# A change to a kernel

A Trainium2 kernel in Tile. Each change is traced through the code before it is run; then its result is given, and at the end why.

## The inputs

From the reference program:

~~~python
D_MODEL = 2048
BATCH = 1
SEQ = 256
DEPTH = 2
CHUNK = 64
Q_BLOCK = 128
HEAD_DIM = 128
EPS = 1e-6
A_HEADS = 6
A_DIM = A_HEADS * HEAD_DIM
B_HEADS = 6
B_Q_LORA = 512
B_KV_LORA = 256
B_NOPE = 128
B_ROPE = 64
B_V = 128
B_DIM = B_HEADS * B_V
ROPE_THETA = 10000.0
C_HEADS = 4
C_QK = 64
C_V = 2 * C_QK
C_DIM = C_HEADS * C_V
REL_BUCKETS = 32
REL_MAX_DIST = 128
D_MIX = A_DIM + B_DIM + C_DIM
IN_SIZES = (A_DIM, A_DIM, A_DIM, A_HEADS, A_DIM,
            B_Q_LORA, B_KV_LORA, B_ROPE, B_DIM,
            2 * C_HEADS * C_QK, 2 * C_HEADS * C_QK, C_DIM, C_DIM)
IN_OFFSETS = tuple(int(v) for v in np.cumsum(IN_SIZES)[:-1])
N_IN = int(sum(IN_SIZES))
kernel_name = "hybrid_fox_mla_diff_stream_encoder"
_drawn_inputs = setup_inputs
def setup_inputs(seed: int = 0) -> dict:
    key = jax.random.key(seed)
    ks = jax.random.split(key, 20)
    nrm = lambda k, shape, s: jax.random.normal(k, shape, jnp.float32) * s
    return {
        "x": nrm(ks[0], (BATCH, SEQ, D_MODEL), 1.0),
        "norm_g": 1.0 + nrm(ks[1], (DEPTH, D_MODEL), 0.02),
        "w_in": nrm(ks[2], (DEPTH, D_MODEL, N_IN), D_MODEL ** -0.5),
        "b_forget": jax.random.uniform(ks[3], (DEPTH, A_HEADS), jnp.float32, 1.0, 4.0),
        "mla_q_norm_g": 1.0 + nrm(ks[4], (DEPTH, B_Q_LORA), 0.02),
        "w_uq": nrm(ks[5], (DEPTH, B_Q_LORA, B_HEADS * (B_NOPE + B_ROPE)), B_Q_LORA ** -0.5),
        "mla_kv_norm_g": 1.0 + nrm(ks[6], (DEPTH, B_KV_LORA), 0.02),
        "w_ukv": nrm(ks[7], (DEPTH, B_KV_LORA, B_HEADS * (B_NOPE + B_V)), B_KV_LORA ** -0.5),
        "lambda_q1": nrm(ks[8], (DEPTH, C_QK), 0.1),
        "lambda_k1": nrm(ks[9], (DEPTH, C_QK), 0.1),
        "lambda_q2": nrm(ks[10], (DEPTH, C_QK), 0.1),
        "lambda_k2": nrm(ks[11], (DEPTH, C_QK), 0.1),
        "diff_subln_g": 1.0 + nrm(ks[12], (DEPTH, C_V), 0.02),
        "rel_bias": nrm(ks[13], (REL_BUCKETS, C_HEADS), 0.5),
        "w_out": nrm(ks[14], (DEPTH, D_MIX, D_MODEL), D_MIX ** -0.5),
        "final_norm_g": 1.0 + nrm(ks[15], (D_MODEL,), 0.02),
    }
def setup_inputs(seed=0):
    import zlib
    import numpy as np
    out = dict(_drawn_inputs(seed))
    spreads = {}
    factors = {'norm_g': 3.759,
     'mla_q_norm_g': 8.0,
     'mla_kv_norm_g': 8.0,
     'lambda_q1': 5.182,
     'lambda_k1': 2.682,
     'lambda_q2': 3.393,
     'lambda_k2': 4.754,
     'diff_subln_g': 8.0,
     'final_norm_g': 2.745}
    for name, (base, spread) in spreads.items():
        noise = np.random.default_rng([zlib.crc32(name.encode()), seed]).standard_normal(out[name].shape)
        drawn = base * np.exp(spread * noise) if base else spread * noise
        out[name] = __import__('jax').numpy.asarray(drawn.astype(out[name].dtype))
    for name, factor in factors.items():
        out[name] = (out[name] * factor).astype(out[name].dtype)
    return out
~~~

## The kernel

This version passes the check below.

~~~python
import math
from contextlib import ExitStack
import numpy as np
import concourse.bass as bass
import concourse.tile as tile
from concourse import mybir
from concourse._compat import with_exitstack
F32 = mybir.dt.float32
F32R = mybir.dt.float32r
I32 = mybir.dt.int32
AF = mybir.ActivationFunctionType
ALU = mybir.AluOpType
P = 128
D = 2048
S = 256
L = 2
KC = D // P
EPS = 1e-6
NA, NB, NC = 6, 6, 4
QL, KVL, ROPE = 512, 256, 64
SCALE_A = 1.0 / math.sqrt(128)
SCALE_B = 1.0 / math.sqrt(192)
SCALE_C = 1.0 / math.sqrt(64)
BIG = 1.0e30
FLT_BIG = 3.0e38
LAM_INIT = [0.8 - 0.6 * math.exp(-0.3 * l) for l in range(L)]
OFF = {}
_o = 0
for _n, _s in (("aq", 768), ("ak", 768), ("av", 768), ("af", 6), ("ag", 768), ("cq", QL), ("ckv", KVL),
               ("kr", ROPE), ("bg", 768), ("dq", 512), ("dk", 512), ("dv", 512), ("dg", 512)):
    OFF[_n] = _o
    _o += _s
NAT = {"n0": 384 + 6 + ROPE, "n1": 384, "n2": 512}
def layer_slots():
    t = ["n0"]
    t += [f"cq{i}" for i in range(4)] + [f"ckv{i}" for i in range(2)]
    for h in range(3):
        t += [f"aq{h}", f"ak{h}", f"ag{h}"]
    t += ["n1"]
    for h in range(3, 6):
        t += [f"aq{h}", f"ak{h}"] + ([f"ag{h}"] if h < 5 else ["n2", "ag5", "uqr"])
    for h in range(4):
        t += [f"dq{h}", f"dk{h}"] + ([f"dg{h}"] if h < 1 else [])
    for h in range(6):
        t += [f"uqk{h}"] + ([f"uv{h}"] if h % 2 == 0 else []) + [f"bg{h}"]
    t += ["dg1", "dg2", "dg3"]
    t += [f"wo{i}" for i in range(KC)]
    return t
def parts_of(name):
    if name in NAT:
        return [2 * NAT[name]] * 8
    if name == "uqr":
        return [2 * 384] * 2
    if name.startswith("uqk"):
        return [768]
    if name.startswith("uv"):
        return [512]
    return [1024] * 2
SLOTS = [(l, n) for l in range(L) for n in layer_slots()]
PARTS = []
_off = 0
for _l, _n in SLOTS:
    for _w in parts_of(_n):
        PARTS.append((_off, _w))
        _off += P * _w
WTOT = _off
MAXW = max(w for _, w in PARTS)
MIXED = [("a", h) for h in range(6)] + [("d", 0)] + [("b", h) for h in range(4)] + [
    ("d", 1), ("d", 2), ("b", 4), ("b", 5), ("d", 3)]
BLK = ((0, slice(0, 128)), (1, slice(128, 384)))
G0, GF, GQ, GKV, GS, NCOL = 0, 32, 48, 56, 60, 62
CMA, CMB, CID, CTR, CCO, CSI, NCST = 0, 128, 384, 512, 768, 896, 1024
@with_exitstack
def trunk(ctx: ExitStack, tc: tile.TileContext, xT, ws, cols, rows, relw, csts, oneh, out):
    nc = tc.nc
    PSUM = bass.MemoryType.PSUM
    const = ctx.enter_context(tc.tile_pool(name="const", bufs=1))
    wp = ctx.enter_context(tc.tile_pool(name="wp", bufs=1))
    ap_ = ctx.enter_context(tc.tile_pool(name="act", bufs=1))
    tp = ctx.enter_context(tc.tile_pool(name="tmp", bufs=2))
    dr = ctx.enter_context(tc.tile_pool(name="dr", bufs=1, space=bass.MemoryType.DRAM))
    pj = ctx.enter_context(tc.tile_pool(name="pj", bufs=3, space=PSUM))
    pss = ctx.enter_context(tc.tile_pool(name="pss", bufs=2, space=PSUM))
    pst = ctx.enter_context(tc.tile_pool(name="pst", bufs=1, space=PSUM))
    pso = ctx.enter_context(tc.tile_pool(name="pso", bufs=1, space=PSUM))
    psm = ctx.enter_context(tc.tile_pool(name="psm", bufs=1, space=PSUM))
    ctx.enter_context(tc.manual_schedule())
    V, A, G, T = nc.vector, nc.scalar, nc.gpsimd, nc.tensor
    RB, HB = 4, 5
    raw_t, half_t = {}, {}
    st = {"load": 0, "split": 0}
    def load_to(r):
        while st["load"] <= min(r, len(PARTS) - 1):
            i = st["load"]
            off, w = PARTS[i]
            t = wp.tile([P, MAXW], F32, tag="raw", name=f"raw{i}", bufs=RB)
            src = ws[off:off + P * w].rearrange("(p f) -> p f", p=P)
            n = 2 if i == 0 else 1
            for j in range(n):
                if i < 8:
                    load_start(i, j, n)
                c = slice(j * w // n, (j + 1) * w // n)
                nc.sync.dma_start(out=t[:, c], in_=src[:, c])
            raw_t[i] = t
            st["load"] += 1
    def split_to(j):
        while st["split"] <= min(j, len(PARTS) - 1):
            i = st["split"]
            w = PARTS[i][1]
            load_to(i)
            hi = wp.tile([P, MAXW], F32R, tag="whi", name=f"whi{i}", bufs=HB)
            lo = wp.tile([P, MAXW], F32R, tag="wlo", name=f"wlo{i}", bufs=HB)
            src = raw_t.pop(i)[:, :w]
            n = 2 if i == 0 else 1
            for j in range(n):
                if i < 8:
                    split_start(i, j, n)
                c = slice(j * w // n, (j + 1) * w // n)
                A.activation(hi[:, c], src[:, c], AF.Copy)
                V.tensor_tensor(out=lo[:, c], in0=src[:, c], in1=hi[:, c].bitcast(F32), op=ALU.subtract)
            half_t[i] = (hi, lo)
            load_to(i + RB)
            st["split"] += 1
    x0 = []
    def load_start(i, j, n):
        if i % 2 == 0 and j == 0:
            x0.append(ap_.tile([P, 4, S], F32, tag="v", name=f"x0_{i // 2}", bufs=3))
        c = slice(2 * (i % 2) + j, 2 * (i % 2) + j + 2 // n)
        nc.sync.dma_start(out=x0[-1][:, c, :], in_=xT[i // 2].rearrange("p (c t) -> p c t", c=4)[:, c, :])
    def split_start(i, j, n):
        for c in range(2 * i + j, 2 * i + j + 2 // n):
            xc = x0[i // 2][:, c % 4, :]
            X_now.chunk_hi(c, xc)
            X_now.chunk_lo(c, xc)
            X_now.square(c, xc, G, c % 2 == 1)
        if i == 3:
            G.dma_start(out=cst, in_=csts)
            G.dma_start(out=rowt, in_=rows[:, :2 * NA].to_broadcast([P, 2 * NA]))
        elif i == 7:
            G.dma_start(out=relt, in_=relw)
            G.dma_start(out=onet, in_=oneh)
    clock = [0]
    tasks = []
    def later(dt, fn):
        tasks.append((clock[0] + dt, fn))
    def tick(most=3):
        clock[0] += 1
        done = 0
        i = 0
        while i < len(tasks) and done < most:
            if tasks[i][0] <= clock[0]:
                fn = tasks.pop(i)[1]
                fn()
                done += 1
            else:
                i += 1
    nexth = [0]
    def take():
        j = nexth[0]
        nexth[0] += 1
        split_to(j)
        return half_t.pop(j)
    def after():
        split_to(nexth[0] - 1 + HB - 1)
        tick()
    colt = const.tile([P, NCOL], F32, name="colt")
    cst = const.tile([P, NCST], F32, name="cst")
    rowt = const.tile([P, 2 * NA], F32, name="rowt")
    relt = const.tile([32, NC], F32, name="relt")
    onet = ap_.tile([32, 512], F32, tag="rb", name="onet")
    lamc = const.tile([P, L], F32, name="lamc")
    A.dma_start(out=colt, in_=cols)
    epst = const.tile([P, 1], F32, name="epst")
    V.memset(epst, EPS)
    warm = tp.tile([P, 1], F32, tag="nm0", name="warm")
    V.memset(warm, 0.0)
    A.activation(warm, warm, AF.Exp)
    maskA, maskB = cst[:, CMA:CMA + 128], cst[:, CMB:CMB + 256]
    ident, tri = cst[:, CID:CID + P], cst[:, CTR:CTR + 256]
    ones = cst[:, CTR + 128:CTR + 256]
    one = cst[:, CTR + 128:CTR + 129]
    cosF = cst[:, CCO:CCO + 128].rearrange("p (q e) -> p q e", q=2)
    sinF = cst[:, CSI:CSI + 128].rearrange("p (q e) -> p q e", q=2)
    x1d = dr.tile([KC // 4, P, 1024], F32, name="x1d")
    cumd = dr.tile([NA, S], F32, name="cumd")
    reld = dr.tile([NC, P, 512], F32, name="reld")
    def load_x(l, g, eng):
        t = ap_.tile([P, 4, S], F32, tag="v", name=f"xg{l}_{g}", bufs=3)
        src = xT[g] if l == 0 else x1d[g]
        eng.dma_start(out=t, in_=src.rearrange("p (c t) -> p c t", c=4))
        return t
    def newton(y, u, v):
        V.scalar_tensor_tensor(out=u, in0=y, scalar=-0.5, in1=y, op0=ALU.mult, op1=ALU.mult)
        V.tensor_tensor(out=u, in0=u, in1=v, op=ALU.mult)
        V.scalar_tensor_tensor(out=y, in0=u, scalar=1.5, in1=y, op0=ALU.add, op1=ALU.mult)
    def rsqrt(v, n, name, eng=V):
        y = tp.tile([P, n], F32, tag="rsy", name=f"y_{name}")
        u = tp.tile([P, n], F32, tag="rsu", name=f"u_{name}")
        V.tensor_scalar(out=y.bitcast(I32), in0=v.bitcast(I32), scalar1=-0.5, scalar2=1597463007.0,
                        op0=ALU.mult, op1=ALU.add)
        for _ in range(3 if eng is V else 0):
            newton(y, u, v)
        for _ in range(0 if eng is V else 3):
            eng.tensor_tensor(out=u, in0=y, in1=y, op=ALU.mult)
            eng.tensor_tensor(out=u, in0=u, in1=v, op=ALU.mult)
            eng.tensor_scalar(out=u, in0=u, scalar1=-0.5, scalar2=1.5, op0=ALU.mult, op1=ALU.add)
            eng.tensor_tensor(out=y, in0=y, in1=u, op=ALU.mult)
        return y
    class X:
        def __init__(self, l):
            self.l = l
            self.h = ap_.tile([P, KC, 2, S], F32R, tag="h", name=f"h{l}")
            self.sq = ap_.tile([P, S], F32, tag="sqx", name=f"sqx{l}")
        def square(self, c, xc, eng, act=False):
            if c == 0:
                eng.tensor_tensor(out=self.sq, in0=xc, in1=xc, op=ALU.mult)
            else:
                t = tp.tile([P, S], F32, tag="sqt", name=f"sqt{self.l}_{c}")
                if act:
                    A.activation(t, xc, AF.Square)
                else:
                    eng.tensor_tensor(out=t, in0=xc, in1=xc, op=ALU.mult)
                eng.tensor_tensor(out=self.sq, in0=self.sq, in1=t, op=ALU.add)
        def chunk_hi(self, c, xc):
            A.activation(self.h[:, c, 0, :], xc, AF.Copy, scale=self.g(c))
        def chunk_lo(self, c, xc):
            V.scalar_tensor_tensor(out=self.h[:, c, 1, :], in0=xc, scalar=self.g(c),
                                   in1=self.h[:, c, 0, :].bitcast(F32), op0=ALU.mult, op1=ALU.subtract)
        def g(self, c):
            return colt[:, G0 + 16 * self.l + c:G0 + 16 * self.l + c + 1]
    def sums(dst, sq):
        for q in range(2):
            T.matmul(dst[:, q:q + 1], lhsT=sq[:, q * P:(q + 1) * P], rhs=one, start=True, stop=True)
    def spread(dst, col):
        n = col.shape[1]
        for q in range(n):
            T.matmul(dst[:, q * P:(q + 1) * P], lhsT=col[:, q:q + 1].to_broadcast([P, P]), rhs=ident,
                     start=True, stop=True)
    X_now = X(0)
    load_to(RB - 1)
    def rel_task():
        p = psm.tile([P, 512], F32, tag="psm", name="ps_rel")
        T.matmul(p[:NC, :], lhsT=relt, rhs=onet, start=True, stop=True)
        t = ap_.tile([NC, 512], F32, tag="v", name="relrow", bufs=3)
        A.activation(t, p[:NC, :], AF.Copy, scale=-1.0)
        G.dma_start(out=reld, in_=t.unsqueeze(1).to_broadcast([NC, P, 512]))
    def lam_task():
        lamt = ap_.tile([P, 2 * 4 * 64], F32, tag="v", name="lamt", bufs=3)
        G.dma_start(out=lamt, in_=rows[:, 2 * NA:].to_broadcast([P, 2 * 4 * 64]))
        later(4, lambda: lam_go(lamt))
    def lam_go(lamt):
        lv = lamt.rearrange("p (l k e) -> p l k e", l=L, k=4)
        for l in range(L):
            pr = tp.tile([P, 2, 64], F32, tag="junk", name=f"lampr{l}", bufs=1)
            V.tensor_tensor(out=pr[:, 0, :], in0=lv[:, l, 0, :], in1=lv[:, l, 1, :], op=ALU.mult)
            V.tensor_tensor(out=pr[:, 1, :], in0=lv[:, l, 2, :], in1=lv[:, l, 3, :], op=ALU.mult)
            sm = tp.tile([P, 2], F32, tag="lamsm", name=f"lamsm{l}", bufs=1)
            V.reduce_sum(out=sm, in_=pr, axis=mybir.AxisListType.X)
            A.activation(sm, sm, AF.Exp)
            V.tensor_tensor(out=lamc[:, l:l + 1], in0=sm[:, 0:1], in1=sm[:, 1:2], op=ALU.subtract)
            V.tensor_scalar(out=lamc[:, l:l + 1], in0=lamc[:, l:l + 1], scalar1=LAM_INIT[l], scalar2=None,
                            op0=ALU.add)
    class Layer:
        def __init__(self, l, x):
            self.l, self.x = l, x
            self.n = f"L{l}"
            self.m = ap_.tile([P, KC, 2, S], F32R, tag="m2", name=f"m{l}")
            self.mixed = set()
            self.v, self.qk, self.bias, self.sg, self.ct = {}, {}, {}, {}, {}
        def stat(self):
            p = psm.tile([P, 512], F32, tag="psm", name=f"ps_st{self.n}")
            sums(p, self.x.sq)
            v = tp.tile([P, 2], F32, tag="rsv", name=f"v_x{self.n}")
            V.tensor_scalar(out=v, in0=p[:, 0:2], scalar1=1.0 / D, scalar2=EPS, op0=ALU.mult, op1=ALU.add)
            y = rsqrt(v, 2, f"x{self.n}")
            self.rs = ap_.tile([P, 2], F32, tag="rs", name=f"rs{self.n}")
            V.tensor_copy(out=self.rs, in_=y)
            self.rsb = ap_.tile([P, S], F32, tag="rsb", name=f"rsb{self.n}")
            def go():
                p2 = psm.tile([P, 512], F32, tag="psm", name=f"ps_sp{self.n}")
                spread(p2, self.rs)
                V.tensor_copy(out=self.rsb, in_=p2[:, :S])
            return go
        def feat(self, ps, k0, n, hi, lo, wcol, src, wide=True):
            act, kc = src
            for i in range(n):
                k = k0 + i
                w = slice(wcol + i * P, wcol + (i + 1) * P)
                first, last = k == 0, k == kc - 1
                if wide:
                    T.matmul(ps, lhsT=hi[:, w], rhs=act[:, k, :, :].rearrange("p s t -> p (s t)"), start=first,
                             stop=False)
                    T.matmul(ps[:, S:], lhsT=lo[:, w], rhs=act[:, k, 0, :], start=False, stop=last)
                else:
                    T.matmul(ps, lhsT=hi[:, w], rhs=act[:, k, 0, :], start=first, stop=False)
                    T.matmul(ps, lhsT=hi[:, w], rhs=act[:, k, 1, :], start=False, stop=False)
                    T.matmul(ps, lhsT=lo[:, w], rhs=act[:, k, 0, :], start=False, stop=last)
        def natural(self, pq, k0, n, hi, lo, width, src):
            act, kc = src
            for i in range(n):
                k = k0 + i
                w = slice(i * width, (i + 1) * width)
                for q in pq:
                    t = slice(q * P, (q + 1) * P)
                    T.matmul(pq[q][:, :width], lhsT=act[:, k, 0, t], rhs=hi[:, w], start=(k == 0), stop=False)
                    T.matmul(pq[q][:, :width], lhsT=act[:, k, 0, t], rhs=lo[:, w], start=False, stop=False)
                    T.matmul(pq[q][:, :width], lhsT=act[:, k, 1, t], rhs=hi[:, w], start=False, stop=(k == kc - 1))
        def run(self, name):
            src = (self.x.h, KC)
            if name in NAT:
                w = NAT[name]
                pool, tag = (pss, "pss") if name == "n0" else (pj, "pj")
                pq = {q: pool.tile([P, 512], F32, tag=tag, name=f"pj{self.n}{name}_{q}") for q in range(2)}
                for j in range(8):
                    hi, lo = take()
                    self.natural(pq, 2 * j, 2, hi, lo, w, src)
                    after()
                if name == "n0":
                    later(4, lambda: self.post_n0(pq))
                else:
                    getattr(self, "post_" + name)(pq)
            elif name == "uqr":
                pq = {q: pj.tile([P, 512], F32, tag="pj", name=f"pj{self.n}{name}_{q}") for q in range(2)}
                for j in range(2):
                    hi, lo = take()
                    self.natural(pq, 2 * j, 2, hi, lo, 384, self.cqs)
                    after()
                self.post_uqr(pq)
            elif name.startswith("uqk"):
                h = int(name[3:])
                hi, lo = take()
                ps = pj.tile([P, 512], F32, tag="pj", name=f"pj{self.n}uq{h}")
                self.feat(ps[:, :S], 0, 4, hi, lo, 0, self.cqs, False)
                self.feat(ps[:, S:], 0, 2, hi, lo, 512, self.ckvs, False)
                after()
                self.qk["b", h] = qk = ap_.tile([P, 2 * S], F32, tag="qk", name=f"qk{self.n}b{h}", bufs=2)
                V.tensor_tensor(out=qk, in0=ps, in1=self.rb, op=ALU.mult)
                later(1, lambda: self.split("b", h, 2))
            elif name.startswith("uv"):
                h = int(name[2:])
                hi, lo = take()
                ps = pj.tile([P, 512], F32, tag="pj", name=f"pj{self.n}uv{h}")
                for q in range(2):
                    self.natural({q: ps[:, q * S:(q + 1) * S]}, 0, 2, hi, lo, 2 * P, self.ckvs)
                after()
                t = ap_.tile([P, 2, 2 * P], F32, tag="v", name=f"v{self.n}b{h}", bufs=3)
                for q in range(2):
                    A.activation(t[:, q, :], ps[:, q * S:(q + 1) * S], AF.Copy, scale=self.rkv[:, q:q + 1])
                self.v["b", h], self.v["b", h + 1] = (t, 0), (t, 1)
            else:
                ps = pj.tile([P, 512], F32, tag="pj", name=f"pj{self.n}{name}")
                wo = name.startswith("wo")
                if wo:
                    src = (self.m, KC)
                wide = (self.l, name) != (L - 1, f"wo{KC - 1}")
                for j in range(2):
                    while wo and not self.mixed.issuperset(range(8 * j + 8)):
                        tick(4)
                    hi, lo = take()
                    self.feat(ps if wide else ps[:, :S], 8 * j, 8, hi, lo, 0, src, wide)
                    after()
                kind = name.rstrip("0123456789")
                getattr(self, "post_" + kind)(int(name[len(kind):]), ps)
        def whole(self, ps):
            t = tp.tile([P, S], F32, tag="half", name=f"t{self.n}{ps.name}")
            A.activation(t, ps[:, S:], AF.Copy)
            V.tensor_tensor(out=t, in0=ps[:, :S], in1=t, op=ALU.add)
            return t
        def post_v(self, pq, grp, h0, n, rs):
            t = ap_.tile([P, 2, n * P], F32, tag="v", name=f"v{self.n}{grp}{h0}", bufs=3)
            for q in range(2):
                A.activation(t[:, q, :], pq[q][:, :n * P], AF.Copy, scale=rs[:, q:q + 1])
            for i in range(n):
                self.v[grp, h0 + i] = (t, i)
        def post_n0(self, pq):
            n, l = self.n, self.l
            z = tp.tile([P, 2, NA], F32, tag="fz", name=f"fz{n}", bufs=1)
            for q in range(2):
                V.scalar_tensor_tensor(out=z[:, q, :], in0=pq[q][:, 384:390], scalar=self.rs[:, q:q + 1],
                                       in1=rowt[:, NA * l:NA * (l + 1)], op0=ALU.mult, op1=ALU.add)
            kx = tp.tile([P, 2, ROPE], F32, tag="gt", name=f"kx{n}", bufs=1)
            self.post_v(pq, "a", 0, 3, self.rs)
            for q in range(2):
                A.activation(kx[:, q, :], pq[q][:, 390:454], AF.Copy, scale=self.rs[:, q:q + 1])
            e = tp.tile([P, 2, NA], F32, tag="fe", name=f"fe{n}", bufs=1)
            lf = tp.tile([P, 2, NA], F32, tag="lf", name=f"lf{n}", bufs=1)
            V.scalar_tensor_tensor(out=e, in0=z, scalar=-1.0, in1=z, op0=ALU.mult, op1=ALU.max)
            def logs():
                A.activation(e, e, AF.Exp, scale=-1.0)
                A.activation(e, e, AF.Ln, bias=1.0)
                later(1, lambda: V.scalar_tensor_tensor(out=lf, in0=z, scalar=0.0, in1=e, op0=ALU.min,
                                                        op1=ALU.subtract))
                later(3, cums)
            kp = tp.tile([P, 2, 192], F32, tag="qb", name=f"kp{n}", bufs=1)
            G.memset(kp, 0.0)
            b = tp.tile([P, 2, ROPE], F32, tag="junk", name=f"kb{n}", bufs=1)
            G.tensor_tensor(out=b[:, :, 0:32], in0=kx[:, :, 32:64], in1=sinF[:, :, 0:32], op=ALU.mult)
            G.tensor_tensor(out=b[:, :, 32:64], in0=kx[:, :, 0:32], in1=sinF[:, :, 32:64], op=ALU.mult)
            G.tensor_tensor(out=kx, in0=kx, in1=cosF, op=ALU.mult)
            G.tensor_tensor(out=kp[:, :, 64:128], in0=kx, in1=b, op=ALU.add)
            def cums():
                p = psm.tile([P, 512], F32, tag="psm", name=f"ps_cum{n}")
                T.matmul(p[:NA, 0:S], lhsT=lf[:, 0, :], rhs=tri, start=True, stop=False)
                T.matmul(p[:NA, P:S], lhsT=lf[:, 1, :], rhs=tri[:, 0:P], start=False, stop=True)
                c = tp.tile([NA, S], F32, tag="m", name=f"cumr{n}")
                V.tensor_copy(out=c, in_=p[:NA, 0:S])
                G.dma_start(out=cumd, in_=c)
                self.cum_rows(0)
                later(2, cumq)
            def cumq():
                p = psm.tile([P, 512], F32, tag="psm", name=f"ps_cuq{n}")
                T.matmul(p[:, 0:NA], lhsT=tri[:, 0:P], rhs=lf[:, 0, :], start=True, stop=True)
                T.matmul(p[:, NA:2 * NA], lhsT=ones, rhs=lf[:, 0, :], start=True, stop=False)
                T.matmul(p[:, NA:2 * NA], lhsT=tri[:, 0:P], rhs=lf[:, 1, :], start=False, stop=True)
                self.cumq = ap_.tile([P, 2, NA], F32, tag="cumq", name=f"cumq{n}")
                V.tensor_copy(out=self.cumq.rearrange("p q h -> p (q h)"), in_=p[:, 0:2 * NA])
            def keyT():
                p = psm.tile([P, 512], F32, tag="psm", name=f"ps_krT{n}")
                for q in range(2):
                    T.transpose(p[:, q * P:(q + 1) * P], kp[:, q, 64:192], ident)
                    T.transpose(p[:, S + q * P:S + (q + 1) * P], kp[:, q, 0:128], ident)
                p = p.rearrange("p (a t) -> p a t", a=2)
                self.krT = ap_.tile([P, 2, P], F32, tag="krT", name=f"krT{n}")
                self.krh = ap_.tile([P, 2, S], F32R, tag="krh", name=f"krh{n}")
                self.krl = ap_.tile([P, 2, S], F32R, tag="krl", name=f"krl{n}")
                A.activation(self.krT, p[:, :, 0:P], AF.Copy)
                A.activation(self.krh, p, AF.Copy)
                V.tensor_tensor(out=self.krl, in0=p, in1=self.krh.bitcast(F32), op=ALU.subtract)
            later(2, logs)
            later(6, keyT)
        def cum_rows(self, h):
            self.cumb = ap_.tile([P, 3, S], F32, tag="big", name=f"cumb{self.n}{h}")
            G.dma_start(out=self.cumb, in_=cumd[h:h + 3].unsqueeze(0).to_broadcast([P, 3, S]))
        def post_n1(self, pq):
            self.post_v(pq, "a", 3, 3, self.rs)
        def post_n2(self, pq):
            self.post_v(pq, "d", 0, 4, self.rs)
        def post_q(self, grp, h, ps, scale):
            self.qk[grp, h] = qk = ap_.tile([P, 2 * S], F32, tag="qk", name=f"qk{self.n}{grp}{h}", bufs=2)
            V.scalar_tensor_tensor(out=qk[:, :S], in0=self.whole(ps), scalar=-scale, in1=self.rsb,
                                   op0=ALU.mult, op1=ALU.mult)
        def post_k(self, grp, h, ps):
            V.tensor_tensor(out=self.qk[grp, h][:, S:], in0=self.whole(ps), in1=self.rsb, op=ALU.mult)
            later(1, lambda: self.split(grp, h, 1))
        def split(self, grp, h, dt):
            qk = self.qk.pop((grp, h))
            hi = ap_.tile([P, 384], F32R, tag="qkhi", name=f"qkhi{self.n}{grp}{h}", bufs=2)
            lo = ap_.tile([P, 384], F32R, tag="qklo", name=f"qklo{self.n}{grp}{h}", bufs=2)
            A.activation(hi, qk[:, P:], AF.Copy)
            V.tensor_tensor(out=lo, in0=qk[:, P:], in1=hi.bitcast(F32), op=ALU.subtract)
            later(dt, lambda: self.scores(grp, h, qk, hi, lo))
        def post_aq(self, h, ps):
            later(1, lambda: self.decay(h))
            self.post_q("a", h, ps, SCALE_A)
        def post_ak(self, h, ps):
            self.post_k("a", h, ps)
        def relative(self, h):
            self.bias["d", h] = b = tp.tile([P, 384], F32, tag="dec", name=f"rel{self.n}{h}")
            base = reld[:]
            for c0, n, first in ((0, 128, 255), (128, 256, 127)):
                G.dma_start(out=b[:, c0:c0 + n],
                            in_=bass.AP(base.tensor, base.offset + h * P * 512 + first, [[511, P], [1, n]]))
            G.memset(b[0:64, 64:128], BIG)
            G.memset(b[0:64, 320:384], BIG)
        def post_dq(self, h, ps):
            self.relative(h)
            self.post_q("d", h, ps, SCALE_C)
        def post_dk(self, h, ps):
            self.post_k("d", h, ps)
        def gate(self, grp, h, ps):
            g = tp.tile([P, S], F32, tag="g", name=f"g{self.n}{grp}{h}")
            V.tensor_tensor(out=g, in0=self.whole(ps), in1=self.rsb, op=ALU.mult)
            def curve():
                t = tp.tile([P, S], F32, tag="gt", name=f"gt{self.n}{grp}{h}", bufs=1)
                A.activation(t, g, AF.Tanh, scale=0.5)
                later(1, lambda: go(t))
            def go(t):
                s = ap_.tile([P, S], F32, tag="sg", name=f"sg{self.n}{grp}{h}", bufs=3)
                V.scalar_tensor_tensor(out=s, in0=t, scalar=1.0, in1=g, op0=ALU.add, op1=ALU.mult)
                self.sg[grp, h] = s
                if grp == "d":
                    self.join(h)
            later(1, curve)
        def post_ag(self, h, ps):
            self.gate("a", h, ps)
        def post_bg(self, h, ps):
            self.gate("b", h, ps)
        def post_dg(self, h, ps):
            self.gate("d", h, ps)
        def join(self, h):
            if h in self.ct and ("d", h) in self.sg:
                self.mix(MIXED.index(("d", h)), self.ct.pop(h), 0.5 * (1.0 - LAM_INIT[self.l]), self.sg.pop(("d", h)))
        def mix(self, c, o, scale, s):
            m = tp.tile([P, S], F32, tag="m", name=f"m{self.n}{c}")
            V.scalar_tensor_tensor(out=m, in0=o, scalar=scale, in1=s, op0=ALU.mult, op1=ALU.mult)
            def split():
                A.activation(self.m[:, c, 0, :], m, AF.Copy)
                G.tensor_tensor(out=self.m[:, c, 1, :], in0=m, in1=self.m[:, c, 0, :].bitcast(F32),
                                op=ALU.subtract)
                self.mixed.add(c)
            later(1, split)
        def latent(self, i, ps, first, last, name, gcol):
            if i == 0:
                h = ap_.tile([P, 4 if name == "cq" else 2, 2, S], F32R, tag=name, name=f"{name}{self.n}")
                sq = ap_.tile([P, S], F32, tag="sqx" if name == "cq" else "ckvsq", name=f"{name}sq{self.n}")
                self.lat = getattr(self, "lat", {})
                self.lat[name] = (h, sq)
            h, sq = self.lat[name]
            t = tp.tile([P, S], F32, tag="g", name=f"lt{self.n}{name}{i}")
            V.tensor_tensor(out=t, in0=self.whole(ps), in1=self.rsb, op=ALU.mult)
            g = colt[:, gcol + i:gcol + i + 1]
            later(1, lambda: A.activation(h[:, i, 0, :], t, AF.Copy, scale=g))
            later(2, lambda: V.scalar_tensor_tensor(out=h[:, i, 1, :], in0=t, scalar=g,
                                                    in1=h[:, i, 0, :].bitcast(F32), op0=ALU.mult, op1=ALU.subtract))
            if i == 0:
                G.tensor_tensor(out=sq, in0=t, in1=t, op=ALU.mult)
            else:
                u = tp.tile([P, S], F32, tag="sqt", name=f"ls{self.n}{name}{i}")
                G.tensor_tensor(out=u, in0=t, in1=t, op=ALU.mult)
                G.tensor_tensor(out=sq, in0=sq, in1=u, op=ALU.add)
        def post_cq(self, i, ps):
            self.latent(i, ps, i == 0, i == 3, "cq", GQ + 4 * self.l)
        def post_ckv(self, i, ps):
            self.latent(i, ps, i == 0, i == 1, "ckv", GKV + 2 * self.l)
            if i == 1:
                self.cqs, self.ckvs = (self.lat["cq"][0], 4), (self.lat["ckv"][0], 2)
                later(6, self.latstat)
        def latstat(self):
            n = self.n
            p = psm.tile([P, 512], F32, tag="psm", name=f"ps_ls{n}")
            sums(p[:, 0:2], self.lat["cq"][1])
            sums(p[:, 2:4], self.lat["ckv"][1])
            v = tp.tile([P, 4], F32, tag="rsv4", name=f"v_l{n}", bufs=1)
            V.tensor_scalar(out=v[:, 0:2], in0=p[:, 0:2], scalar1=1.0 / QL, scalar2=EPS, op0=ALU.mult, op1=ALU.add)
            V.tensor_scalar(out=v[:, 2:4], in0=p[:, 2:4], scalar1=1.0 / KVL, scalar2=EPS, op0=ALU.mult, op1=ALU.add)
            y = rsqrt(v, 4, f"l{n}")
            self.rl = ap_.tile([P, 4], F32, tag="rl", name=f"rl{n}")
            V.tensor_scalar(out=self.rl[:, 0:2], in0=y[:, 0:2], scalar1=-SCALE_B, scalar2=None, op0=ALU.mult)
            V.tensor_copy(out=self.rl[:, 2:4], in_=y[:, 2:4])
            self.rqs, self.rkv = self.rl[:, 0:2], self.rl[:, 2:4]
            def go():
                p2 = psm.tile([P, 512], F32, tag="psm", name=f"ps_lb{n}")
                spread(p2, self.rl)
                self.rb = ap_.tile([P, 2 * S], F32, tag="rb", name=f"rb{n}")
                A.activation(self.rb, p2, AF.Copy)
            later(2, go)
        def post_uqr(self, pq):
            n = self.n
            self.qrT = ap_.tile([P, 3, P], F32, tag="big", name=f"qrT{n}")
            self.qrh = ap_.tile([P, 3, P], F32R, tag="qrh", name=f"qrh{n}")
            self.qrl = ap_.tile([P, 3, P], F32R, tag="qrl", name=f"qrl{n}")
            for q in range(2):
                qx = tp.tile([P, NB, ROPE], F32, tag="s1", name=f"qx{n}{q}")
                A.activation(qx.rearrange("p h e -> p (h e)"), pq[q][:, :384], AF.Copy, scale=self.rqs[:, q:q + 1])
                b = tp.tile([P, NB, ROPE], F32, tag="qb", name=f"qb{n}{q}", bufs=1)
                G.tensor_tensor(out=b[:, :, 0:32], in0=qx[:, :, 32:64],
                                in1=sinF[:, q, 0:32].unsqueeze(1).to_broadcast([P, NB, 32]), op=ALU.mult)
                G.tensor_tensor(out=b[:, :, 32:64], in0=qx[:, :, 0:32],
                                in1=sinF[:, q, 32:64].unsqueeze(1).to_broadcast([P, NB, 32]), op=ALU.mult)
                G.tensor_tensor(out=qx, in0=qx, in1=cosF[:, q, :].unsqueeze(1).to_broadcast([P, NB, ROPE]),
                                op=ALU.mult)
                G.tensor_tensor(out=qx, in0=qx, in1=b, op=ALU.add)
                def go(q=q, qx=qx):
                    p = psm.tile([P, 512], F32, tag="psm", name=f"ps_qr{n}{q}")
                    for i in range(3):
                        T.transpose(p[:, i * P:(i + 1) * P], qx[:, 2 * i:2 * i + 2, :].rearrange("p h e -> p (h e)"),
                                    ident)
                    p = p[:, :384].rearrange("p (i t) -> p i t", i=3)
                    A.activation(self.qrh if q else self.qrT, p, AF.Copy)
                    if q:
                        V.tensor_tensor(out=self.qrl, in0=p, in1=self.qrh.bitcast(F32), op=ALU.subtract)
                later(4 + q, go)
        def decay(self, h):
            self.bias["a", h] = b = tp.tile([P, 384], F32, tag="dec", name=f"dec{self.n}{h}")
            cq = [self.cumq[:, t, h:h + 1] for t in range(2)]
            rows = self.cumb[:, h % 3, :]
            for o, t, k in ((0, 0, 0), (256, 1, 128)):
                V.scalar_tensor_tensor(out=b[:, o:o + P], in0=rows[:, k:k + P], scalar=cq[t], in1=maskA,
                                       op0=ALU.subtract, op1=ALU.add)
            V.tensor_scalar(out=b[:, P:2 * P], in0=rows[:, 0:P], scalar1=cq[1], scalar2=None, op0=ALU.subtract)
            if h == 2:
                self.cum_rows(3)
        def scores(self, grp, h, qk, hi, lo):
            n = f"{self.n}{grp}{h}"
            rows = [slice(0, 64), slice(64, 128)] if grp == "d" else [slice(0, P)]
            if grp == "b":
                bias = (maskB[:, P:], maskB)
            else:
                b = self.bias.pop((grp, h))
                bias = [b[:, c] for _, c in BLK]
            ss, ms = [], []
            for i, r in enumerate(rows):
                ps = pss.tile([P, 512], F32, tag="pss", name=f"pss{n}_{i}")
                prods = [(0, qk[r, 0:P], qk[r, S:S + P])]
                for a, b in ((hi, hi), (hi, lo), (lo, hi)):
                    prods.append((1, a[r, 0:P], b[r, P:384]))
                if grp == "b":
                    prods.insert(1, (0, self.qrT[:, h // 2, :], self.krT[:, h % 2, :]))
                    for a, b in ((self.qrh, self.krh), (self.qrh, self.krl), (self.qrl, self.krh)):
                        prods.append((1, a[:, h // 2, :], b[:, h % 2, :]))
                for j, (t, a, b) in enumerate(prods):
                    T.matmul(ps[:, BLK[t][1]], lhsT=a, rhs=b, start=(j == 0 or prods[j - 1][0] != t),
                             stop=(j + 1 == len(prods) or prods[j + 1][0] != t))
                s = tp.tile([P, 384], F32, tag=f"s{i}", name=f"s{n}_{i}")
                m = tp.tile([P, 2], F32, tag=f"nm{i}", name=f"nm{n}_{i}")
                for t, c in BLK:
                    V.tensor_tensor_reduce(out=s[:, c], in0=ps[:, c], in1=bias[t], scale=1.0, scalar=FLT_BIG,
                                           op0=ALU.add, op1=ALU.min, accum_out=m[:, t:t + 1])
                ss.append(s)
                ms.append(m)
            later(1, lambda: self.exps(grp, h, ss, ms))
        def exps(self, grp, h, ss, ms):
            e = tp.tile([P, 4], F32, tag="es", name=f"es{self.n}{grp}{h}")
            for i, (s, m) in enumerate(zip(ss, ms)):
                for t, c in BLK:
                    A.activation(s[:, c], s[:, c], AF.Exp, bias=m[:, t:t + 1], scale=-1.0,
                                 accum_out=e[:, 2 * i + t:2 * i + t + 1])
            later(1, lambda: self.norms(grp, h, ss, e))
        def norms(self, grp, h, ss, e):
            n = 2 * len(ss)
            r = tp.tile([P, 4], F32, tag="r", name=f"r{self.n}{grp}{h}")
            V.reciprocal(out=r[:, :n], in_=e[:, :n])
            s = ss[0]
            if grp == "d":
                s2 = ss[1]
                V.tensor_scalar(out=r[:, 2:4], in0=r[:, 2:4], scalar1=lamc[:, self.l:self.l + 1], scalar2=None,
                                op0=ALU.mult)
                for t, c in BLK:
                    V.tensor_scalar(out=s2[:, c], in0=s2[:, c], scalar1=r[:, 2 + t:3 + t], scalar2=None, op0=ALU.mult)
            for t, c in BLK:
                if grp == "d":
                    V.scalar_tensor_tensor(out=s[:, c], in0=s[:, c], scalar=r[:, t:t + 1], in1=s2[:, c],
                                           op0=ALU.mult, op1=ALU.subtract)
                else:
                    V.tensor_scalar(out=s[:, c], in0=s[:, c], scalar1=r[:, t:t + 1], scalar2=None, op0=ALU.mult)
            later(2, lambda: self.turn(grp, h, s))
        def turn(self, grp, h, s):
            n = f"{self.n}{grp}{h}"
            p = pst.tile([P, 512], F32, tag="pst", name=f"pst{n}")
            for i in range(3):
                T.transpose(p[:, i * P:(i + 1) * P], s[:, i * P:(i + 1) * P], ident)
            w = tp.tile([P, 384], F32, tag="w", name=f"w{n}")
            A.activation(w, p[:, :384], AF.Copy)
            later(2, lambda: self.values(grp, h, w))
        def values(self, grp, h, w):
            n = f"{self.n}{grp}{h}"
            if grp != "d" and (grp, h) not in self.sg:
                return later(1, lambda: self.values(grp, h, w))
            vt, i = self.v.pop((grp, h))
            v0, v1 = vt[:, 0, i * P:(i + 1) * P], vt[:, 1, i * P:(i + 1) * P]
            o = pso.tile([P, 512], F32, tag="pso", name=f"pso{n}")
            if grp != "d":
                T.matmul(o[:, 0:S], lhsT=v0, rhs=w[:, 0:S], start=True, stop=False)
                T.matmul(o[:, P:S], lhsT=v1, rhs=w[:, S:384], start=False, stop=True)
                self.mix(MIXED.index((grp, h)), o[:, 0:S], 0.5, self.sg.pop((grp, h)))
                return
            T.matmul(o[:, 0:P], lhsT=w[:, 0:P], rhs=v0, start=True, stop=True)
            T.matmul(o[:, P:S], lhsT=w[:, P:S], rhs=v0, start=True, stop=False)
            T.matmul(o[:, P:S], lhsT=w[:, S:384], rhs=v1, start=False, stop=True)
            if h == 0:
                self.ssd = ap_.tile([P, NC, 2], F32, tag="ssd", name=f"ssd{self.n}")
            c = ap_.tile([P, S], F32, tag="cn", name=f"cn{n}", bufs=2)
            A.activation(c, o[:, 0:S], AF.Copy)
            for t in range(2):
                j = tp.tile([P, P], F32, tag="junk", name=f"junk{n}{t}", bufs=1)
                A.activation(j, o[:, t * P:(t + 1) * P], AF.Square, accum_out=self.ssd[:, h, t:t + 1])
            def inverse():
                v = tp.tile([P, 2], F32, tag="rsv", name=f"v_d{n}")
                V.tensor_scalar(out=v, in0=self.ssd[:, h, :], scalar1=1.0 / 128, scalar2=EPS,
                                op0=ALU.mult, op1=ALU.add)
                y = rsqrt(v, 2, f"d{n}", G)
                later(2, lambda: scale(y))
            def scale(y):
                for t in range(2):
                    V.tensor_scalar(out=c[:, t * P:(t + 1) * P], in0=c[:, t * P:(t + 1) * P], scalar1=y[:, t:t + 1],
                                    scalar2=None, op0=ALU.mult)
                later(1, go)
            def go():
                p = psm.tile([P, 512], F32, tag="psm", name=f"psc{n}")
                for t in range(2):
                    T.transpose(p[:, t * P:(t + 1) * P], c[:, t * P:(t + 1) * P], ident)
                ct = ap_.tile([P, S], F32, tag="ct", name=f"ct{n}", bufs=4)
                A.activation(ct, p[:, 0:S], AF.Copy, scale=colt[:, GS + self.l:GS + self.l + 1])
                self.ct[h] = ct
                self.join(h)
            later(1, inverse)
        def begin_out(self):
            self.xg = {}
            if self.l + 1 < L:
                self.xn = X(self.l + 1)
            else:
                self.fin = ap_.tile([P, KC, S], F32, tag="h", name="fin")
                self.xn = None
                self.fsq = ap_.tile([P, S], F32, tag="sqx", name="fsq")
            for g in range(2):
                self.xg[g] = load_x(self.l, g, G)
        def post_wo(self, c, ps):
            g, i = divmod(c, 4)
            if i == 0 and g + 2 < 4:
                self.xg[g + 2] = load_x(self.l, g + 2, G)
            xc = self.xg[g][:, i, :]
            if self.xn is not None or c < KC - 1:
                V.tensor_tensor(out=xc, in0=self.whole(ps), in1=xc, op=ALU.add)
            else:
                V.tensor_tensor(out=xc, in0=ps[:, :S], in1=xc, op=ALU.add)
            if self.xn is not None:
                self.xn.square(c, xc, G)
                later(1, lambda: self.xn.chunk_hi(c, xc))
                later(2, lambda: self.xn.chunk_lo(c, xc))
                if i == 3:
                    G.dma_start(out=x1d[g].rearrange("p (c t) -> p c t", c=4), in_=self.xg[g])
            else:
                if c == 1:
                    t = tp.tile([P, 1], F32, tag="nm0", name="early")
                    A.activation(t, epst, AF.Sqrt)
                A.activation(self.fin[:, c, :], xc, AF.Copy, scale=colt[:, GF + c:GF + c + 1])
                if c == 0:
                    G.tensor_tensor(out=self.fsq, in0=xc, in1=xc, op=ALU.mult)
                    return
                t = tp.tile([P, S], F32, tag="sqt", name=f"fsq{c}")
                if c < KC - 1:
                    G.tensor_tensor(out=t, in0=xc, in1=xc, op=ALU.mult)
                    G.tensor_tensor(out=self.fsq, in0=self.fsq, in1=t, op=ALU.add)
                else:
                    V.tensor_tensor(out=t, in0=xc, in1=xc, op=ALU.mult)
                    self.fsq = (self.fsq, t)
        def finish(self):
            ps = [psm.tile([P, 512], F32, tag="psm", name="ps_fin0"), pso.tile([P, 512], F32, tag="pso", name="ps_fin1")]
            a, b = self.fsq
            for last, sq in ((False, a), (True, b)):
                for q in range(2):
                    T.matmul(ps[q][:, 0:1], lhsT=sq[:, q * P:(q + 1) * P], rhs=one, start=not last, stop=last)
            v = tp.tile([P, 2], F32, tag="rsv", name="v_fin")
            y = tp.tile([P, 2], F32, tag="rsy", name="y_fin")
            u = tp.tile([P, 2], F32, tag="rsu", name="u_fin")
            for q in range(2):
                A.activation(y[:, q:q + 1], ps[q][:, 0:1], AF.Sqrt, scale=1.0 / D, bias=epst)
                V.tensor_scalar(out=v[:, q:q + 1], in0=ps[q][:, 0:1], scalar1=1.0 / D, scalar2=EPS,
                                op0=ALU.mult, op1=ALU.add)
            V.reciprocal(out=y, in_=y)
            newton(y, u, v)
            rb = psm.tile([P, 512], F32, tag="psm", name="ps_finb")
            spread(rb, y)
            c = 0
            for g, n in enumerate((1, 2, 2, 2, 2, 2, 2, 3)):
                f = self.fin[:, c:c + n, :]
                V.tensor_tensor(out=f, in0=f, in1=rb[:, :S].unsqueeze(1).to_broadcast([P, n, S]), op=ALU.mult)
                (A if g % 2 else nc.sync).dma_start(out=out[c:c + n].rearrange("c p t -> p c t"), in_=f)
                c += n
    for l in range(L):
        lay = Layer(l, X_now)
        go = []
        later(9, lambda: go.append(lay.stat()))
        later(10, lambda: go.pop()())
        if l == 0:
            later(15, lam_task)
            later(21, rel_task)
        for name in layer_slots():
            if name == "wo0":
                lay.begin_out()
            lay.run(name)
        X_now = lay.xn
    lay.finish()
def _t5_buckets(rel):
    starts = np.array([8, 12, 16, 23, 32, 46, 64, 91])
    n = np.abs(rel)
    large = 7 + np.searchsorted(starts, n, side="right")
    return (rel > 0) * 16 + np.where(n < 8, n, large)
def _constants():
    f = np.float32
    c = np.zeros((P, NCST), f)
    p = np.arange(P)
    k1 = np.arange(128)
    k2 = np.arange(256)
    c[:, CMA:CMA + 128] = np.where(k1[None] > p[:, None], f(BIG), f(0))
    c[:, CMB + 128:CMB + 256] = np.where(k1[None] // 64 > p[:, None] // 64, f(BIG), f(0))
    c[:, CID:CID + 128] = np.eye(P, dtype=f)
    c[:, CTR:CTR + 256] = (k2[None] >= p[:, None])
    inv = (f(10000.0) ** (-np.arange(32, dtype=f) / f(32))).astype(f)
    for q in range(2):
        ang = (p + 128 * q).astype(f)[:, None] * inv[None]
        co, si = np.cos(ang).astype(f), np.sin(ang).astype(f)
        c[:, CCO + 64 * q:CCO + 64 * (q + 1)] = np.concatenate([co, co], 1)
        c[:, CSI + 64 * q:CSI + 64 * (q + 1)] = np.concatenate([-si, si], 1)
    one = np.zeros((32, 512), f)
    b = _t5_buckets(np.arange(511) - 255)
    one[b, np.arange(511)] = 1
    return c, one
def _pack(w_in, w_uq, w_ukv, w_out):
    def blocks(w, c0, n):
        return w[:, c0:c0 + n].reshape(-1, P, n).transpose(1, 0, 2)
    parts = []
    for l, name in SLOTS:
        wi, uq, ukv = w_in[l], w_uq[l], w_ukv[l]
        wo = w_out[l].reshape(KC, P, D)[[{"a": 0, "b": 6, "d": 12}[g] + h for g, h in MIXED]].reshape(D, D)
        if name == "n0":
            w = np.concatenate([blocks(wi, OFF["av"], 384), blocks(wi, OFF["af"], 6), blocks(wi, OFF["kr"], 64)], 2)
        elif name == "n1":
            w = blocks(wi, OFF["av"] + 384, 384)
        elif name == "n2":
            w = blocks(wi, OFF["dv"], 512)
        elif name == "uqr":
            w = uq.reshape(QL, NB, 192)[:, :, 128:].reshape(4, P, 384).transpose(1, 0, 2)
        elif name.startswith("uqk"):
            h = int(name[3:])
            w = np.concatenate([blocks(uq, 192 * h, 128).reshape(P, 512), blocks(ukv, 256 * h, 128).reshape(P, 256)], 1)
        elif name.startswith("uv"):
            h = int(name[2:])
            w = np.concatenate([blocks(ukv, 256 * i + 128, 128) for i in (h, h + 1)], 2)
        else:
            kind = name.rstrip("0123456789")
            i = int(name[len(kind):])
            w = blocks(wo, P * i, P) if kind == "wo" else blocks(wi, OFF[kind] + P * i, P)
        w = w.reshape(P, -1)
        at = 0
        for tot in parts_of(name):
            parts.append(w[:, at:at + tot].reshape(-1))
            at += tot
    return np.concatenate(parts)
def kernel(**inputs):
    import concourse.bacc as _bacc
    from concourse.bass_utils import run_bass_kernel_spmd as _run
    i = {k: np.asarray(v) for k, v in inputs.items()}
    def col(a, n):
        return a.reshape(-1, n, P).transpose(2, 0, 1).reshape(P, -1)
    cst, one = _constants()
    arrays = {
        "xT": np.ascontiguousarray(i["x"][0].T.reshape(4, 4, P, S).transpose(0, 2, 1, 3).reshape(4, P, 4 * S)),
        "ws": _pack(i["w_in"], i["w_uq"], i["w_ukv"], i["w_out"]),
        "cols": np.ascontiguousarray(np.concatenate([
            col(i["norm_g"], 16), col(i["final_norm_g"], 16), col(i["mla_q_norm_g"], 4), col(i["mla_kv_norm_g"], 2),
            col(i["diff_subln_g"], 1)], 1)),
        "rows": np.ascontiguousarray(np.concatenate([
            i["b_forget"].reshape(-1),
            np.stack([i["lambda_q1"], i["lambda_k1"], i["lambda_q2"], i["lambda_k2"]], 1).reshape(-1)])[None]),
        "relw": np.ascontiguousarray(i["rel_bias"]),
        "csts": cst,
        "oneh": one,
    }
    nc = _bacc.Bacc("TRN2", target_bir_lowering=False, num_devices=1)
    args = {n: nc.dram_tensor(f"in_{n}", a.shape, mybir.dt.from_np(a.dtype), kind="ExternalInput").ap()
            for n, a in arrays.items()}
    out = nc.dram_tensor("out_x", (KC, P, S), F32, kind="ExternalOutput").ap()
    with tile.TileContext(nc) as tc:
        trunk(tc, out=out, **args)
    r = _run(nc, [{f"in_{n}": a for n, a in arrays.items()}], core_ids=[0])
    y = r.results[0]["out_x"]
    return np.ascontiguousarray(y.reshape(D, S).T)[None]
~~~

## The check

Each version is built for the chip and then run in the instruction-level simulator with its race detector on. The run must end, and the outputs must be finite and agree with the reference within bounds. A version can fail by a data race, a semaphore race, a deadlock, NaN or inf, wrong values, a read of memory that it has not written, or a refusal by the build. The simulator fills memory that was never written with NaN and refuses most reads of bytes that still belong to an earlier tile. Tile gives a tile its slot at its first write; tiles of one tag take their slots in the order in which the code first writes them, while other ready work may be reordered; a deadlock over slots is found when the kernel is built.

## Change 1, to the kernel above

~~~diff
--- before.py
+++ after.py
@@ -118,21 +118,31 @@
                 c = slice(j * w // n, (j + 1) * w // n)
                 A.activation(hi[:, c], src[:, c], AF.Copy)
                 V.tensor_tensor(out=lo[:, c], in0=src[:, c], in1=hi[:, c].bitcast(F32), op=ALU.subtract)
+            if 8 <= i < 13:
+                square_start(i - 8)
             half_t[i] = (hi, lo)
             load_to(i + RB)
             st["split"] += 1
-    x0 = []
+    x0 = ap_.tile([P, KC, S], F32, tag="m2", name="x0")
     def load_start(i, j, n):
-        if i % 2 == 0 and j == 0:
-            x0.append(ap_.tile([P, 4, S], F32, tag="v", name=f"x0_{i // 2}", bufs=3))
         c = slice(2 * (i % 2) + j, 2 * (i % 2) + j + 2 // n)
-        nc.sync.dma_start(out=x0[-1][:, c, :], in_=xT[i // 2].rearrange("p (c t) -> p c t", c=4)[:, c, :])
+        nc.sync.dma_start(out=x0[:, 4 * (i // 2):4 * (i // 2) + 4, :][:, c, :],
+                          in_=xT[i // 2].rearrange("p (c t) -> p c t", c=4)[:, c, :])
+    def square_start(i):
+        q = [x0[:, 4 * j:4 * j + 4, :] for j in range(4)]
+        if i < 4:
+            A.activation(q[i], q[i], AF.Square)
+            if i % 2:
+                V.tensor_tensor(out=q[i - 1], in0=q[i - 1], in1=q[i], op=ALU.add)
+        else:
+            V.tensor_tensor(out=q[0], in0=q[0], in1=q[2], op=ALU.add)
+            V.tensor_tensor(out=x0[:, 0:2, :], in0=x0[:, 0:2, :], in1=x0[:, 2:4, :], op=ALU.add)
+            V.tensor_tensor(out=X_now.sq, in0=x0[:, 0, :], in1=x0[:, 1, :], op=ALU.add)
     def split_start(i, j, n):
         for c in range(2 * i + j, 2 * i + j + 2 // n):
-            xc = x0[i // 2][:, c % 4, :]
+            xc = x0[:, c, :]
             X_now.chunk_hi(c, xc)
             X_now.chunk_lo(c, xc)
-            X_now.square(c, xc, G, c % 2 == 1)
         if i == 3:
             G.dma_start(out=cst, in_=csts)
             G.dma_start(out=rowt, in_=rows[:, :2 * NA].to_broadcast([P, 2 * NA]))
@@ -170,6 +180,11 @@
     onet = ap_.tile([32, 512], F32, tag="rb", name="onet")
     lamc = const.tile([P, L], F32, name="lamc")
     A.dma_start(out=colt, in_=cols)
+    idle = tp.tile([P, 384], F32R, tag="qb", name="idle", bufs=1)
+    V.memset(idle.bitcast(F32), 0.0)
+    ps_idle = psm.tile([P, 512], F32, tag="psm", name="ps_idle")
+    for i in range(9):
+        T.matmul(ps_idle[:, :384], lhsT=idle[:, :P], rhs=idle, start=True, stop=True)
     epst = const.tile([P, 1], F32, name="epst")
     V.memset(epst, EPS)
     warm = tp.tile([P, 1], F32, tag="nm0", name="warm")
@@ -211,15 +226,12 @@
             self.l = l
             self.h = ap_.tile([P, KC, 2, S], F32R, tag="h", name=f"h{l}")
             self.sq = ap_.tile([P, S], F32, tag="sqx", name=f"sqx{l}")
-        def square(self, c, xc, eng, act=False):
+        def square(self, c, xc, eng):
             if c == 0:
                 eng.tensor_tensor(out=self.sq, in0=xc, in1=xc, op=ALU.mult)
             else:
                 t = tp.tile([P, S], F32, tag="sqt", name=f"sqt{self.l}_{c}")
-                if act:
-                    A.activation(t, xc, AF.Square)
-                else:
-                    eng.tensor_tensor(out=t, in0=xc, in1=xc, op=ALU.mult)
+                eng.tensor_tensor(out=t, in0=xc, in1=xc, op=ALU.mult)
                 eng.tensor_tensor(out=self.sq, in0=self.sq, in1=t, op=ALU.add)
         def chunk_hi(self, c, xc):
             A.activation(self.h[:, c, 0, :], xc, AF.Copy, scale=self.g(c))
~~~

### Trace

1. The hunks, in the diff's order.
- `split_to` gains `if 8 <= i < 13: square_start(i - 8)`, which touches `x0` and `X_now.sq`.
- `x0` changes from four tiles of tag `v` (bufs=3) to one `[P, KC, S]` F32 tile of tag `m2`, pool `act` (bufs=1).
- `load_start` writes into slices of that tile.
- `square_start` is new: in-place squares on A, tree adds on V, and the last add writes `X_now.sq` (tag `sqx`).
- `split_start` indexes `x0[:, c, :]` and no longer calls `X_now.square`.
- Start-up gains `idle` (tag `qb`, 384 F32R), `ps_idle` (tag `psm`) and nine matmuls.
- `X.square` loses its `act` argument.

2. The slot of `x0`. It takes 16*256*4 = 16384 bytes; `m{l}` under `m2` takes 16*2*256*4 = 32768, so the tag does not grow. Does `m0` meet `x0` in the one slot? `m0` is first written by `A.activation(self.m[:, c, 0, :], m, AF.Copy)` in `mix`, after a whole attention chain. The last use of `x0` is in `square_start(4)`, written earlier, so its release precedes `m0` in order. Tag `v` keeps its 4 KiB maximum through `load_x`. No space trouble here.

3. Indices in `load_start`. For i=0, n=2: j=0 gives `slice(0, 1)`, j=1 gives `slice(1, 2)` of the group 0:4. For i=1: `slice(2, 4)`. For i=7: group 12:16, `slice(2, 4)`, chunks 14 and 15. In `split_start`, i=0 j=0 reads chunk 0, i=0 j=1 chunk 1, i=7 chunks 14 and 15. Each chunk is loaded under the index at which it is read.

4. Arithmetic in `square_start`. Trips 0 to 3 square q0..q3; trip 1 gives q0+q1 in q0, trip 3 gives q2+q3 in q2, trip 4 adds q2 into q0, then chunks 2:4 into 0:2, then chunk 0 plus chunk 1 into `X_now.sq`. All 16 chunks are summed once. The in-place squares follow all `chunk_hi`/`chunk_lo` reads in the order written (split 7 precedes split 8), and Tile orders the write after those reads. The values are correct if all five trips happen in time.

5. When do they happen? The only writer of `X_now.sq` in layer 0 is now `square_start(4)`, reached at split i=12. The reader is `lay.stat()`, queued by `later(9, ...)` at clock 0, whose `sums(p, self.x.sq)` uses `lhsT=sq[...]`. A first count: the k-th `after()` calls `split_to(nexth[0] - 1 + HB - 1)` with nexth=k, so `split_to(k + 3)`; at k=9 that is `split_to(12)`, and `tick()` then makes the clock 9. On that reading split 12 comes just before `stat`.

6. That count needs correcting, because `split_to(j)` does not necessarily run to its argument. Its body has `for j in range(n):`, which rebinds the parameter `j`, and the loop test `while st["split"] <= min(j, len(PARTS) - 1)` reads the rebound value. After a part with n=1, j is 0; after part 0 with n=2, j is 1.

7. The loop by hand with that rebinding.
- First `take()`: `split_to(0)` does i=0, j becomes 1, split=1; 1 <= 1, so i=1 is done, j becomes 0, split=2; 2 <= 0 fails.
- `after` 1: `split_to(4)` does i=2, j becomes 0, split=3; it stops.
- `take` 1: `split_to(1)`, 3 <= 1 fails, nothing is done.
- `after` 2: `split_to(5)` does i=3 only, split=4.
- In general `after` k does only i=k+1 and leaves split=k+2. Each `take` of j=k finds split=k+2 above k and does nothing.
- `after` 7: i=8, `square_start(0)`, clock 7.
- `after` 8: i=9, `square_start(1)`, clock 8. This ends the eight parts of `n0`.
- `after` 9 (first half of `cq0`): i=10, `square_start(2)`, then `tick()` sets clock 9.
- `after` 11: i=12, `square_start(4)`, clock 11.

8. Does `tick` at clock 9 really run `stat`? `tasks` holds `stat` at 9, the spread at 10, `lam_task` at 15, `rel_task` at 21, and `post_n0`, queued at clock 8 for 12. `stat` is first and due, `most=3` allows it, and only `after()` calls `tick()` here because the other call sits under `wo`. So `stat` is emitted at clock 9, with trips 3 and 4 of `square_start` still two ticks away.

9. Is anything else writing `X_now.sq` beforehand? The removed line `X_now.square(c, xc, G, c % 2 == 1)` was the earlier writer: with the same rebinding its last part i=7 came at `after` 6, clock 6, three ticks before `stat`. Nothing replaces it by clock 9. The matmul in `stat` therefore reads a tile that has no write before it. A tile gets its slot at its first write, so it has not even a slot at that read; dependency tracking cannot order a reader behind a write emitted later. This holds on every schedule.

10. The remaining start-up block. `idle` has 384*4 = 1536 bytes, equal to `kp` under `qb`; it is fully set by `V.memset(idle.bitcast(F32), 0.0)` before the matmuls. Each output is 384 fp32 columns in one bank, `start=True`, with 128 stationary columns. `ps_idle` is never read and is released before the next `psm` tile. A point left open: the memset writes through an F32 view while the matmul reads F32R. Whether the builder demands an F32R producer is not printed, and the Trainium skill does not say. Zeros need no rounding, so no value is affected.

11. The other calls of `square`. `self.xn.square(c, xc, G)` in `post_wo` passes three arguments, matching the shortened signature. For layer 1 `sq` is written at c=0 onward, well before that layer's `stat`; the new trips are limited to i below 13, so layer 1 is untouched.

12. Weighing. The space, indices and sum all close. The certain fault is the order of steps 7 to 9: `stat` at clock 9 reads `X_now.sq`, whose sole write is emitted at clock 11. NaN in the outputs would be only its consequence, and a builder refusal over F32R is merely possible. The forecast is a read of memory that was never written.

Verdict before the run: it reads memory that it has not written, or goes out of bounds (chance of passing: 5 in 100).

### Result

The version deadlocked.

~~~text
DeadlockException: Deadlock detected!
Tile raw17_461 (needed by I-462, InstDMACopy from kernel.py::103) is waiting for a slot of tag 'raw' of pool 'wp' (bufs=4); all of that tag's slots are held by raw13_332, raw14_356, raw15_400, raw16_438.
Tile sqx0_115 (needed by I-437, InstTensorTensor from kernel.py::140) is waiting for a slot of tag 'sqx' of pool 'act' (bufs=1); all of that tag's slots are held by cqsqL0_407.
If the tiles on a line above must be live at the same time, raise bufs= for their tag or give some of them another tag.
  line 856, in kernel: with tile.TileContext(nc) as tc:
~~~

## Trying a fix

The second line of the message is the root: `sqx0_115`, first written by the add I-437 in `square_start(4)`, finds the only `sqx` slot held by `cqsqL0_407`. As steps 6 and 7 count, the inner `for j` rebinds the bound of `split_to`, so part 12 is split at `after` 11. `post_cq(0)` follows `after` 10 and writes `cqsqL0` first; its reader `latstat` is emitted much later, behind the blocked V queue. The `raw17_461` line follows: `raw13_332` is freed by V's subtract of split 13, behind I-437. The new `if 8 <= i < 13` set this off. A repair must write `X_now.sq` before `stat` at clock 9. Giving the bound its own name, as `load_to` does, restores the lookahead that the change counts on; another tag would leave `stat` reading too early.

~~~diff
--- before.py
+++ after.py
@@ -104,6 +104,6 @@
             raw_t[i] = t
             st["load"] += 1
-    def split_to(j):
-        while st["split"] <= min(j, len(PARTS) - 1):
+    def split_to(r):
+        while st["split"] <= min(r, len(PARTS) - 1):
             i = st["split"]
             w = PARTS[i][1]
~~~

Now `after` 1 splits parts 1 to 4 and each later `after` k splits part k+3, so part 12 and the write of `X_now.sq` come at `after` 9, just before `tick` runs `stat`. After each call at most four untaken halves live, k to k+3, and the half just used makes five, equal to `HB`. Raw loads keep four slots. The remaining risk is the F32R matmul on the F32 memset of `idle`, which the deadlock could hide. Chance of passing: 84 in 100.

The patched version passed the check.

The run confirms that the bound's own name removes the deadlock and that the F32R matmuls on `idle` build. It settles nothing about the chip. The patch cures the fault: `X_now.sq` is now written before `stat`, and the change's squares stay whole. "The new `if 8 <= i < 13` set this off" is incomplete: removing `X_now.square(c, xc, G, c % 2 == 1)` was needed too. The message prints who holds the `sqx` slot; that the blocked V queue kept back the readers of `cqsqL0` is likely, not printed.

## Why change 1 failed

The rule, from the message and Tile's slots: tiles of one tag take slots in the order of their first writes, and with bufs=1 the holder frees the slot only after its last access. For `cqsqL0` that is `latstat`, queued by `later(6, ...)` after `ckv1`, so, with `manual_schedule` keeping each engine's written order, a first write of `sqx0` between the two cannot be served.

In the starting kernel `X_now.square` wrote `sqx0` from split 0, and `stat` read it before `cqsqL0` was written, so the short lookahead did no harm. The patched version restores that order.

On a chip. The build stops while the instructions are being ordered, so no program exists and nothing reaches a chip.

The trace in hindsight. Step 9 had the late write but drew the wrong end: it noted that the tile "has not even a slot at that read" and never asked who takes the `sqx` slot first. Step 1 names the tag, and `latent` prints `tag="sqx" if name == "cq" else "ckvsq"`. Step 2 asked which tiles meet in a slot for `m2` only (for `v` it gave just a size), and step 12's claim that the space closes left `sqx` out.

The rebinding count in steps 6 and 7 is right and the ids confirm it. Step 8 has a small slip: after clock 9, trip 3 (i=11, `after` 10) is one tick away, and only trip 4 is two. The early read in `stat` stands in the printed order, but the build stopped first, so its own outcome was not run. The patched version lacks it: step 5's first count now holds, with the last sum at `after` 9, just before the `tick()` that emits `stat`.

To carry over. When a change delays a tile's first write, list every other tile of its tag, and, with bufs=1 under `manual_schedule`, check by the emission order that none is first written before it and held by a reader that comes after.
